# A change to a kernel

A Trainium2 kernel in raw Bass. Each change is traced through the code before it is run; then its result is given, and at the end why.

## The inputs

From the reference program:

~~~python
D_MODEL = 1024
BATCH = 1
SEQ = 256
DEPTH = 1
N_MIXERS = 2
ATT_HEADS = 8
ATT_HEAD_DIM = D_MODEL // ATT_HEADS
MOBA_BLOCK = 256
MOBA_TOPK = 3
MOBA_QUERY_CHUNK = 32
MLSTM_HEADS = 8
MLSTM_DV = D_MODEL // MLSTM_HEADS
MLSTM_DQK = MLSTM_DV // 2
MLSTM_CHUNK = 64
GATE_SOFTCAP = 15.0
D_FF = 4 * D_MODEL
RMS_EPS = 1e-6
N_ATTN_LAYERS = (DEPTH + N_MIXERS - 1) // N_MIXERS
N_MLSTM_LAYERS = DEPTH // N_MIXERS
DEPTH_2 = 2
N_A_LAYERS = DEPTH_2 // 2
N_B_LAYERS = DEPTH_2 - N_A_LAYERS
HGRN_EXPAND = 128
HGRN_HEADS = D_MODEL // HGRN_EXPAND
HGRN_DK = HGRN_EXPAND
HGRN_DV = D_MODEL // HGRN_HEADS
HGRN_D_KEY = HGRN_HEADS * HGRN_DK
HGRN_D_VAL = HGRN_HEADS * HGRN_DV
HGRN_CHUNK = 64
NSA_HEADS = 16
NSA_KV_HEADS = 4
NSA_GROUP = NSA_HEADS // NSA_KV_HEADS
NSA_HEAD_DIM = D_MODEL // NSA_HEADS
NSA_Q_WIDTH = NSA_HEADS * NSA_HEAD_DIM
N_BRANCH = 3
CMP_BLOCK = 32
CMP_STRIDE = 16
CMP_HIDDEN = 256
SEL_BLOCK = 64
N_SELECT = 16
WINDOW = 512
Q_BLOCK = 128
ROPE_THETA = 10000.0
def setup_inputs(seed=0):
    out = dict(first_inputs(seed))
    for name, value in second_inputs(seed + 1).items():
        if name != "x":
            out[name + "_2"] = value
    return out
def setup_inputs(seed=0):
    import zlib
    import numpy as np
    out = dict(_drawn_inputs(seed))
    spreads = {}
    factors = {'ada_b_2': 3.36,
     'norm_mix_2': 8.0,
     'norm_ffn_2': 8.0,
     'hgrn_out_norm_2': 8.0,
     'kv_ada_b_2': 8.0,
     'kv_norm_2': 28.311,
     'nsa_k_norm_2': 28.271,
     'cmp_pos_2': 34.426,
     'nsa_q_norm_2': 28.24}
    for name, (base, spread) in spreads.items():
        noise = np.random.default_rng([zlib.crc32(name.encode()), seed]).standard_normal(out[name].shape)
        drawn = base * np.exp(spread * noise) if base else spread * noise
        out[name] = __import__('jax').numpy.asarray(drawn.astype(out[name].dtype))
    for name, factor in factors.items():
        out[name] = (out[name] * factor).astype(out[name].dtype)
    return out
~~~

## The kernel

This version passes the check below. Parts that the changes do not touch are left out, as marked.

~~~python
from contextlib import ExitStack
import numpy as np
import concourse.bass as bass
from concourse import mybir
F32 = mybir.dt.float32
F32R = mybir.dt.float32r
BF16 = mybir.dt.bfloat16
ALU = mybir.AluOpType
ACT = mybir.ActivationFunctionType
AX = mybir.AxisListType.X
P = 128
T = 256
TT = T // P
D = 1024
KD = D // P
# ... lines 16 to 29 left out
Q_QKV = 0
Q_WO = Q_QKV + N_QKV
Q_FF1 = Q_WO + N_ACC
Q_HIN = Q_FF1 + N_FF1
Q_HOUT = Q_HIN + N_HIN
Q_F2A = Q_HOUT + N_ACC
# ... lines 36 to 48 left out
M_L0, M_L1, M_L2, M_KV, M_L3, M_END = 0, 6, 12, 18, 22, 28
# ... lines 50 to 58 left out
VR = {"mix_pre": 0, "ffn_pre": 8, "mix2": 16, "ffn2": 32, "kvn": 48, "pos": 56}
def constants():
    t = np.arange(P)
    ident = np.eye(P, dtype=np.float32)
    q, k = t[:, None], t[None, :]
    dist = np.concatenate([np.where(k <= q, k - q, NEG), k - (q + P) + 0 * q, np.where(k <= q, k - q, NEG)], 1)
    caus = np.concatenate([np.where(k <= q, 0, NEG), 0.0 * (k + q), np.where(k <= q, 0, NEG)], 1)
    ml = np.zeros((P, NL + 2, P), np.float32)
    mask = np.zeros((P, NL - 1, P // 2), np.float32)
    u, x = t[:, None], t[None, :]
    for i, m in enumerate(LEVELS):
        mid = x // (2 * m) * (2 * m) + m
        second = x >= mid
        ml[:, i] = np.where(second, (u >= mid) & (u <= x), (u > x) & (u < mid))
        if i:
            later = x[:, (x[0] // m) % 2 == 1]
            mask[:, i - 1] = (u // (2 * m) == later // (2 * m)) & (u < later // (2 * m) * (2 * m) + m)
    ml[:, NL] = u > x
    ml[:, NL + 1] = u <= x
    inv = 1.0 / (10000.0 ** (np.arange(0, DN, 2, dtype=np.float32) / np.float32(DN)))
    ang = np.arange(T, dtype=np.float32)[:, None] * inv[None, :].astype(np.float32)
    rope = np.stack([np.cos(ang), np.sin(ang)], 1).astype(np.float32)
    rope = rope.reshape(TT, P, 2 * (DN // 2)).transpose(1, 0, 2).reshape(P, -1)
    tok = np.arange(T).reshape(TT, P).T
    seen = (np.arange(NCMP) * CS + CB - 1)[None, None, :] <= tok[:, :, None]
    cmask = np.concatenate([np.where(seen, 0.0, NEG), np.full((P, TT, 1), NEG)], 2).reshape(P, -1)
    selv = np.zeros((P, 2, 8, 16), np.float32)
    for c in range(NCMP):
        for h in range(NKV):
            for hq in range(NH):
                if hq // NG == h:
                    selv[c * NKV + h, hq // 8, hq % 8, c] = 1
    bm = (t[:, None] // 16 == np.arange(8)[None, :]).astype(np.float32)
    f = lambda a: np.ascontiguousarray(a.reshape(P, -1), dtype=np.float32)
    return {
        "k_small": f(np.concatenate([ident, rope, cmask, seen.any(2), bm], 1)),
        "k_select": f(selv),
        "k_dist": f(np.concatenate([dist, caus], 1)),
        "k_levels": f(np.concatenate([ml.reshape(P, -1), mask.reshape(P, -1)], 1)),
    }
# ... lines 99 to 105 left out
def build(nc, a, out):
    with ExitStack() as ctx:
        def sb(name, shape, dt=F32):
            return ctx.enter_context(nc.sbuf_tensor(name, shape, dt))
        def sem(name):
            return ctx.enter_context(nc.semaphore(name))
        raw = sb("raw", [P, 4, 2048])
        whi = sb("whi", [P, 4, 2048], F32R)
        wlo = sb("wlo", [P, 4, 2048], F32R)
        adaw = sb("adaw", [P, 2, 2048])
        crow = sb("crow", [P, D])
        xhi = sb("xhi", [P, KD, T], F32R)
        xlo = sb("xlo", [P, KD, T], F32R)
        hhi = sb("hhi", [P, 4, T], F32R)
        hlo = sb("hlo", [P, 4, T], F32R)
# ... lines 121 to 128 stand in the diff
        stat = sb("stat", [P, 64])
        ss = stat[:, 0:2]
        rstd = stat[:, 2:4]
# ... lines 132 to 134 left out
        identb = sb("identb", [P, P], BF16)
        causb = sb("causb", [P, 384], BF16)
        AR = 16592
        arena = sb("arena", [P, AR])
        psum = ctx.enter_context(nc.psum_tensor("psum", [P, 8, 512], F32))
# ... lines 140 to 142 left out
        ident = cst("ident")
        def area(lo, *shape):
            n = int(np.prod(shape))
            v = arena[:, lo:lo + n]
            if len(shape) == 1:
                return v
            names = "abcde"[:len(shape)]
            return v.rearrange(f"p ({' '.join(names)}) -> p {' '.join(names)}", **{k: s for k, s in zip(names, shape)})
# ... lines 151 to 158 stand in the diff
        qkv = area(0, TT, 3 * D)
        qkT = area(6144, 2, 512)
        pb1 = area(7936, 2, 384)
# ... lines 162 to 233 left out
        raw_full = [sem(f"raw_full{s}") for s in range(4)]
        hi_ready = [sem(f"hi_ready{s}") for s in range(4)]
        lo_ready = [sem(f"lo_ready{s}") for s in range(4)]
        used = [sem(f"used{s}") for s in range(4)]
        ada_full = [sem(f"ada_full{s}") for s in range(2)]
# ... lines 239 to 246 stand in the diff
        p_sq, p_rstd, p_res = [sem("p_" + s) for s in ("sq", "rstd", "res")]
        evac_a, evac_d = sem("evac_a"), sem("evac_d")
        acc_done, acc_half = sem("acc_done"), sem("acc_half")
        half_hi, half_lo = sem("half_hi"), sem("half_lo")
        act_done, gate_done, h_turned, h_sq, h_hi, h_lo = [sem(s) for s in ("act_done", "gate_done", "h_turned", "h_sq", "h_hi", "h_lo")]
        bg_turned, bg_saved = sem("bg_turned"), sem("bg_saved")
        a_qk, a_qks, a_s, a_m, a_e, a_pt, a_pts, a_o, a_os = [sem("a_" + s) for s in ("qk", "qks", "s", "m", "e", "pt", "pts", "o", "os")]
        t_turned, t_hi, t_x = sem("t_turned"), sem("t_hi"), sem("t_x")
        lev_in, dist_in, bias_ready = sem("lev_in"), sem("dist_in"), sem("bias_ready")
        g_d, g_f = sem("g_d"), sem("g_f")
        r_qk, r_qks, r_e, r_ee, r_z, r_k, r_s, r_am, r_o, r_os = [
            sem("r_" + s) for s in ("qk", "qks", "e", "ee", "z", "k", "s", "am", "o", "os")]
        r_k7, r_c, r_cs = sem("r_k7"), sem("r_c"), sem("r_cs")
        g_hi, g_lo, ml_ready = sem("g_hi"), sem("g_lo"), sem("ml_ready")
        r_ms, r_rs, r_n = sem("r_ms"), sem("r_rs"), sem("r_n")
        nsa_in, norms_in = sem("nsa_in"), sem("norms_in")
        dve, actc, poolc = sem("dve_chain"), sem("act_chain"), sem("pool_chain")
        k_ = {n: sem("k_" + n) for n in ("even", "evens", "wgh", "wgl", "flat", "hid", "hidst", "hidT", "hids", "kc", "kcs", "sq", "rs", "kcd", "kct", "kcts",
                                         "vb", "vbs", "krope", "kT", "kTs", "g", "gts", "gT", "gs", "gm", "qsq", "ksq", "qT", "qTs", "qr0", "qr1", "qrT", "qrTs",
                                         "cs", "cm", "ce", "cp", "cT", "cTs", "co", "cos", "tables", "clear", "free", "mask")}
        w_s, w_m, w_e, w_pt, w_pts, w_o, w_os, w_sum, v_one = [sem("w_" + s) for s in ("s", "m", "e", "pt", "pts", "o", "os", "sum", "one")]
        out_done = sem("out_done")
# ... lines 269 to 295 left out
        def _(sp):
            def free_slot(s, n):
                if isinstance(n, int) and n == Q_CMP + 1:
                    sp.wait_ge(used[s], n)
                elif not isinstance(n, int) or n > 0:
                    wait(sp, hi_ready[s], n)
                    wait(sp, lo_ready[s], n)
            def wide(w, s, n, nb, width=512):
                free_slot(s, n)
                v = w.rearrange("(h kt p) n -> h p kt n", h=2, p=P)[s % 2]
                dst = raw[:, s, 0:4 * width].rearrange("p (k n) -> p k n", k=4)
                sp.dma_start(dst, v[:, :, bass.ds(nb * width, width)]).then_inc(raw_full[s], 32)
            def deep(w, s, n, g, kt=2):
# ... lines 309 to 311 left out
                sp.dma_start(dst, v[:, bass.ds(g * kt, kt), :]).then_inc(raw_full[s], 32)
            def gated(w, s, n, fb):
# ... lines 314 to 316 left out
                sp.dma_start(dst[:, :, 0:256], v[:, :, bass.ds(fb * 256, 256)]).then_inc(raw_full[s], 16)
                sp.dma_start(dst[:, :, 256:512], v[:, :, bass.ds(fb * 256 + FFN, 256)]).then_inc(raw_full[s], 16)
            def pair(w, s, n, c0, c1):
# ... lines 320 to 322 left out
                sp.dma_start(dst[:, :, 0:256], v[:, :, bass.ds(c0, 256)]).then_inc(raw_full[s], 16)
                sp.dma_start(dst[:, :, 256:512], v[:, :, bass.ds(c1, 256)]).then_inc(raw_full[s], 16)
            def ada(w, half, m, nb):
                if not isinstance(m, int) or m > 0:
                    sp.wait_ge(ada_used[half], m)
                dst = adaw[:, half, :].rearrange("p (c k) -> p c k", c=2)
                sp.dma_start(dst, w.rearrange("(c p) k -> p c k", p=P)[:, bass.ds(nb * 4 + 2 * half, 2), :]).then_inc(ada_full[half], 16)
# ... lines 330 to 343 stand in the diff
                    if t < N_QKV:
                        wide(w, s, t + Q_QKV, 2 * t + s // 2)
                    else:
                        deep(a["attn_w_o"][0], s, Q_WO, s)
# ... lines 348 to 435 left out
            for s, n in ((2, Q_KVB), (3, Q_KVB), (0, Q_CMP), (1, Q_CMP)):
                free_slot(s, n)
                j, half = (0, s - 2) if s > 1 else (1, s)
                sp.dma_start(raw[:, s, :].rearrange("p (k n) -> p k n", k=8),
                             a["cmp_w1_2"][j].rearrange("(g k p) n -> g p k n", g=2, p=P)[half]).then_inc(raw_full[s], 32)
# ... lines 441 to 450 left out
            for i in range(TT):
                for f in range(2):
                    c = slice(512 * f, 512 * f + 512)
                    sp.wait_ge(p_res, 10 + 2 * i + f + 1)
                    sp.dma_start(out[0].rearrange("(i p) d -> p i d", p=P)[:, i, c], res[:, i, c]).then_inc(out_done, 16)
            sp.wait_ge(out_done, 64)
        @block.gpsimd
# ... lines 458 to 463 stand in the diff
            def rsqrt(src, dst, tmp, n, mean, done):
                chain(gp.tensor_scalar(tmp, src, mean, EPS, ALU.mult, ALU.add))
                gp.tensor_tensor(dst, tmp, n, ALU.pow).then_inc(done, 1)
            def norm(j, i):
                pool.wait_ge(n_sq, 2 * j + i + 1)
                rsqrt(ss[:, i:i + 1], rstd[:, i:i + 1], stat[:, 40 + i:41 + i], mhalf[:, 0:1], 1.0 / D, n_rstd)
# ... lines 470 to 476 left out
            def pair_rsqrt(p):
                pool.wait_ge(r_ms, 2 * p + 2)
# ... lines 479 to 485 stand in the diff
            for i in range(TT):
                post(0, i)
            norms(1)
            pool.wait_ge(p_res, 2)
            gp.dma_start(gain_b[:], a["norm_ffn_post"][0].partition_broadcast(P)).then_inc(gain_in, 16)
# ... lines 491 to 494 left out
            gp.dma_start(lev, a["k_levels"]).then_inc(lev_in, 16)
            pool.wait_ge(n_x, 12)
            gp.memset(am[0], 0.0)
            gp.memset(am[1], 0.0).then_inc(pool_set, 1)
            pool.wait_ge(ada_used[0], A_HOUT)
            pool.wait_ge(ada_used[1], A_HOUT)
            for n in range(2 * HH):
# ... lines 502 to 510 left out
                if i == 0:
                    gp.tensor_tensor(ke7[h % 2], ee[0][:, NL, :], kT, ALU.mult).then_inc(r_k7, 1)
# ... lines 513 to 546 left out
            for g in range(2):
# ... lines 548 to 550 left out
                for j in range(2):
                    pos = vcol[:, VR["pos"] + 16 * j + 8 * g:VR["pos"] + 16 * j + 8 * g + 8]
# ... lines 553 to 570 left out
            for u in range(UNITS):
# ... lines 572 to 578 left out
                gp.tensor_tensor(o, o, og2[u % 2], ALU.add).then_inc(w_sum, 1)
            norms(5)
        @block.scalar
        def _(act):
            sc = nc.scalar
            chain = Chain(act, actc)
            unsent = [0] * 4
            def split(s, n, width=2048):
                act.wait_ge(raw_full[s], 32 * n + (32 - 32 * unsent[s]))
                if not isinstance(n, int) or n > 0:
                    act.wait_ge(used[s], n)
                if isinstance(n, int) and n == Q_HOUT:
                    act.wait_ge(norms_in, 16)
                    sc.mul(whi[:, s, :], raw[:, s, :], onb).then_inc(hi_ready[s], 1)
                else:
                    sc.copy(whi[:, s, 0:width], raw[:, s, 0:width]).then_inc(hi_ready[s], 1)
            def split_halves(n, u):
                act.wait_ge(raw_full[0], 32 * n + (32 - 32 * unsent[0]))
                act.wait_ge(used[0], n)
                sc.copy(whi[:, 0, 0:1024], raw[:, 0, 0:1024]).then_inc(half_hi, 1)
                sc.copy(whi[:, 0, 1024:2048], raw[:, 0, 1024:2048]).then_inc(hi_ready[0], 1)
            def norm_square(j, i):
                act.wait_ge(p_res, 2 * (j - 1) + i + 1)
# ... lines 602 to 608 stand in the diff
                if i == 0:
                    act.wait_ge(acc_done, k + 1)
                else:
                    act.wait_ge(used[3], ACC_END[k] + 1)
                sc.activation(junk[:, i, :], psum[:, 2 * i:2 * i + 2, :].rearrange("p b n -> p (b n)"), ACT.Square,
                              accum_out=stat[:, 36 + i:37 + i]).then_inc(p_sq, 1)
            def turn_high(k, b):
                act.wait_ge(t_turned, 4 * k + b + 1)
                sc.copy(xhi[:, 2 * b:2 * b + 2, :], psum[:, 4 + b, :].rearrange("p (k t) -> p k t", k=2)).then_inc(t_hi, 1)
            def turn(k):
                for b in range(4):
                    turn_high(k, b)
# ... lines 621 to 642 stand in the diff
                act.wait_ge(x_in[i], 16)
                sc.activation(y[:, i, :], res[:, i, :], ACT.Square, accum_out=ss[:, i:i + 1]).then_inc(n_sq, 1)
# ... lines 645 to 650 stand in the diff
            for h in range(H1):
                ins = sc.mul(slopeb[:, h, :], ident, 2.0 ** -(8.0 * (h + 1) / H1))
            ins.then_inc(bias_ready, 1)
            act.wait_ge(bias_ready, 1)
            def evac_scaled(t, p):
                act.wait_ge(used[2 * p + 1], t + (Q_QKV + 1))
                act.wait_ge(n_rstd, 1)
                sc.mul(qkv[:, 0, bass.ds(t * 1024 + p * 512, 512)], psum[:, 2 * p, :], rstd[:, 0:1]).then_inc(evac_a, 1)
            def qk_scale(h, bank):
# ... lines 660 to 663 left out
                sc.copy(qkT[:, h % 2, T:2 * T], psum[:, bank, T:2 * T]).then_inc(a_qks, 1)
# ... lines 665 to 695 left out
            norm_high(1, 0)
            post(0, 1)
            norm_square(1, 0)
            norm_high(1, 1)
# ... lines 700 to 706 stand in the diff
                for i in range(TT):
                    act.wait_ge(n_rstd, 2 + i + 1)
                    sc.activation(relu[:, i, :], psum[:, (0 if first else 4) + i, :], ACT.Relu, scale=rstd[:, i:i + 1]).then_inc(act_done, 1)
                split(1, t + (Q_FF1 + 1))
                split(2, t + Q_FF1)
                for b in range(2):
# ... lines 713 to 716 left out
                    if last and b == 1:
                        act.wait_ge(used[3], t + Q_FF1)
                    sc.copy(hhi[:, 2 * b:2 * b + 2, :], sq[:, 2 * b:2 * b + 2, :]).then_inc(h_hi, 1)
# ... lines 720 to 801 left out
            act.wait_ge(pool_set, 2)
# ... lines 803 to 821 left out
            def up_starts(q0, k, j):
# ... lines 823 to 825 left out
                norm_high(k, 0)
                norm_high(k, 1)
# ... lines 828 to 834 stand in the diff
                for i in range(TT):
                    sc.activation(sil[:, i, :], psum[:, (0 if first else 4) + i, 0:256], ACT.Silu).then_inc(act_done, 1)
# ... lines 837 to 844 left out
                sc.copy(hhi[:, h0:h0 + 2, :], psum[:, 6, :].rearrange("p (k t) -> p k t", k=2)).then_inc(h_hi, 1)
# ... lines 846 to 856 left out
            sc.copy(wgh[:, :, 0:48], wgs).then_inc(k_["wgh"], 1)
# ... lines 858 to 864 left out
            sc.copy(gT[0:48, :], psum[0:48, 4, 0:T]).then_inc(k_["gts"], 1)
# ... lines 866 to 966 left out
        def _(v):
            ve = nc.vector
            chain = Chain(v, dve)
            def split(s, n, width=2048):
                v.wait_ge(hi_ready[s], n + 1)
                if isinstance(n, int) and n == Q_HOUT:
                    v.wait_ge(norms_in, 16)
                    ve.scalar_tensor_tensor(wlo[:, s, :], raw[:, s, :], onb, whi[:, s, :].bitcast(F32), ALU.mult,
                                            ALU.subtract).then_inc(lo_ready[s], 1)
                else:
                    ve.tensor_tensor(wlo[:, s, 0:width], raw[:, s, 0:width], whi[:, s, 0:width].bitcast(F32),
                                     ALU.subtract).then_inc(lo_ready[s], 1)
            def split_halves(n, u):
                v.wait_ge(half_hi, u)
                ve.tensor_tensor(wlo[:, 0, 0:1024], raw[:, 0, 0:1024], whi[:, 0, 0:1024].bitcast(F32), ALU.subtract).then_inc(half_lo, 1)
                v.wait_ge(hi_ready[0], n + 1)
                ve.tensor_tensor(wlo[:, 0, 1024:2048], raw[:, 0, 1024:2048], whi[:, 0, 1024:2048].bitcast(F32),
                                 ALU.subtract).then_inc(lo_ready[0], 1)
            def ada(m, half):
                v.wait_ge(ada_full[half], 16 * m + 16)
                for j in range(2):
                    w = adaw[:, half, j * D:(j + 1) * D]
                    ins = ve.scalar_tensor_tensor(w, w, 1.0, crow[:], ALU.mult, ALU.mult,
                                                  accum_out=adacol[:, bass.ds(m * 4 + (2 * half + j), 1)])
                ins.then_inc(ada_used[half], 1)
            def mods(key, gain, upto, n=24):
# ... lines 993 to 999 stand in the diff
            def affine_cols(c, gain):
                chain(ve.tensor_copy(sh[:], adacol[:, c:c + 8]))
                chain(ve.scalar_tensor_tensor(gs[:], adacol[:, c + 8:c + 16], 1.0, vcol[:, gain:gain + 8], ALU.add, ALU.mult))
# ... lines 1003 to 1006 left out
            def normed_tile(k, j, i, shift=True):
                affine(k, j, i, 0, shift)
                affine(k, j, i, 1, shift)
# ... lines 1010 to 1016 stand in the diff
                    dst = xf[:, kt, i * P:(i + 1) * P]
                    if shift:
                        ins = ve.tensor_scalar(dst, src, gs[:, kt:kt + 1], sh[:, kt:kt + 1], ALU.mult, ALU.add)
                    else:
                        ins = ve.tensor_scalar(dst, src, gs[:, kt:kt + 1], None, ALU.mult)
                ins.then_inc(n_affine, 1)
            def low(k, i, g):
                v.wait_ge(n_hi, 4 * k + 2 * i + g + 1)
                c = slice(i * P, (i + 1) * P)
                ve.tensor_tensor(xlo[:, 4 * g:4 * g + 4, c], xf[:, 4 * g:4 * g + 4, c],
                                 xhi[:, 4 * g:4 * g + 4, c].bitcast(F32), ALU.subtract).then_inc(n_x, 1)
            def turn_low(k, b):
                v.wait_ge(t_hi, 4 * k + b + 1)
                ve.tensor_tensor(xlo[:, 2 * b:2 * b + 2, :], psum[:, 4 + b, :].rearrange("p (k t) -> p k t", k=2),
                                 xhi[:, 2 * b:2 * b + 2, :].bitcast(F32), ALU.subtract).then_inc(t_x, 1)
# ... lines 1032 to 1034 left out
            def evac(n, p, dst):
                v.wait_ge(used[2 * p + 1], n + 1)
                ve.tensor_copy(dst, psum[:, 2 * p + 1, 0:dst.shape[-1]]).then_inc(evac_d, 1)
            def gained(k, i):
# ... lines 1039 to 1041 left out
                else:
                    v.wait_ge(used[3], ACC_END[k] + 1)
# ... lines 1044 to 1046 left out
            def gated_half(k, i, f, slot=3):
# ... lines 1048 to 1052 left out
                else:
                    v.wait_ge(used[slot], ACC_END[k] + 1)
# ... lines 1055 to 1067 left out
                    added(i, 0, 1)
                    gated_half(k, i, 1)
                    added(i, 1, 2).then_inc(p_res, 1)
# ... lines 1071 to 1086 stand in the diff
            def qkv_step(t, first=False, last=False):
                def evac_scaled(p):
                    v.wait_ge(used[2 * p + 1], t + (Q_QKV + 1))
# ... lines 1090 to 1154 left out
            split(0, Q_FF1)
            split(1, Q_FF1)
            residual(0, 0)
            normed_tile(1, 1, 0, False)
            residual(0, 1)
# ... lines 1160 to 1166 stand in the diff
                    ada(m, 0)
                    ada(m, 1)
                split(1, t + (Q_FF1 + 1))
                if more is not None:
                    ada(more, 0)
                    ada(more, 1)
                split(2, t + Q_FF1)
                for b in range(2):
                    v.wait_ge(h_hi, 2 * t + b + 1)
                    ve.tensor_tensor(hlo[:, 2 * b:2 * b + 2, :], sq[:, 2 * b:2 * b + 2, :],
                                     hhi[:, 2 * b:2 * b + 2, :].bitcast(F32), ALU.subtract).then_inc(h_lo, 1)
# ... lines 1178 to 1236 left out
            def pick(h):
# ... lines 1238 to 1241 left out
                for l, m in enumerate(LEVELS[1:]):
                    src = s2[:, :, 64 + 64 * l:128 + 64 * l].rearrange("p i (j r) -> p i j r", r=m)
# ... lines 1244 to 1285 left out
            def split_one(n, c):
                if c == 0:
                    v.wait_ge(hi_ready[1], n + 1)
                w = slice(1024 * c, 1024 * c + 1024)
                ins = ve.tensor_tensor(wlo[:, 1, w], raw[:, 1, w], whi[:, 1, w].bitcast(F32), ALU.subtract)
                if c == 1:
                    ins.then_inc(lo_ready[1], 1)
            def up_starts(q0, k, j, g, m=None):
# ... lines 1294 to 1302 left out
                normed_tile(k, j, 1)
                gate_save(g, 2)
            up_starts(Q_F2A, 3, 3, 1, A_HOUT)
            def mlp2(t, q0, hb, gb, m=None, first=False, nxt=2048, last=False, end=False):
# ... lines 1307 to 1313 stand in the diff
                    ada(m, 1 if end else 0)
                for i in range(TT):
                    v.wait_ge(act_done, 2 * t + (gb + 16 + i + 1))
# ... lines 1317 to 1330 left out
                ve.tensor_tensor(hlo[:, h0:h0 + 2, :], psum[:, 6, :].rearrange("p (k t) -> p k t", k=2),
                                 hhi[:, h0:h0 + 2, :].bitcast(F32), ALU.subtract).then_inc(h_lo, 1)
# ... lines 1333 to 1510 left out
        def _(pe):
            te = nc.tensor
            def mm(dst, lhsT, rhs, start=True, stop=True, open_=False):
                return te.matmul(dst, lhsT, rhs, start=start, stop=stop, skip_group_check=open_)
            def three(dst, lhi, llo, s, c0, n, start, stop, open_=False):
                wh, wl = whi[:, s, c0:c0 + n], wlo[:, s, c0:c0 + n]
                mm(dst, lhi, wh, start, False, open_)
# ... lines 1518 to 1526 stand in the diff
                x = y if j > 1 else res
                for kt in range(KD):
                    g, q = kt // 4, kt % 4
                    ins = te.transpose(psum[:, 4 + 2 * i + g, q * P:(q + 1) * P], x[:, i, kt * P:(kt + 1) * P], ident)
                    if q == 3:
                        ins.then_inc(n_turned, 1)
            def keep(n, bank):
                for _ in range(n):
                    mm(psum[:, bank, 0:384], identb[:], causb[:])
# ... lines 1536 to 1544 left out
            def item_ready(s, n):
                pe.wait_ge(lo_ready[s], n + 1)
            def project(n, g, width=512, fresh=None, between=None, last=None):
                for p in range(2):
# ... lines 1549 to 1551 left out
                    for half in range(2):
                        s = 2 * p + half
                        item_ready(s, n)
                        for i in range(TT):
                            if fresh is not None and p == 0:
                                pe.wait_ge(n_x, 4 * fresh + 2 * i + half + 1)
# ... lines 1558 to 1562 left out
            def project_part(n, p, half, i, width=512):
                s = 2 * p + half
                for k in range(4):
                    kt = 4 * half + k
                    ins = three(psum[:, 2 * p + i, 0:width], xhi[:, kt, i * P:(i + 1) * P], xlo[:, kt, i * P:(i + 1) * P],
                                s, k * width, width, kt == 0, kt == KD - 1)
                if i == TT - 1:
                    ins.then_inc(used[s], 1)
                return ins
# ... lines 1572 to 1586 left out
            def accumulate(n, turned, gated=None, late=None, next_norm=None, early_high=False, second=None):
# ... lines 1588 to 1629 left out
                for i in range(TT):
                    for f in range(2):
                        for s in (2, 3):
# ... lines 1633 to 1640 left out
                            if i == 1 and f == 1:
                                ins.then_inc(used[s], 1)
                            elif s == 3:
                                ins.then_inc(acc_done if f else acc_half, 1)
            def gate(key, k, bank=4):
                pe.wait_ge(aff_ready, ("order", 0, 1, "kv", 2, 3).index(key))
                wait(pe, bg_saved, k)
                for kt in range(KD):
                    c = LCOL[key] + 16 + kt
                    ins = mm(psum[:, bank + kt // 4, (kt % 4) * P:(kt % 4 + 1) * P], adacol[:, c:c + 1].to_broadcast([P, P]), ident)
                ins.then_inc(bg_turned, 1)
# ... lines 1652 to 1676 stand in the diff
                    for i in range(TT):
                        ins = te.transpose(psum[:, bank, j * T + i * P:j * T + (i + 1) * P],
                                           qkv[:, i, j * D + h * DH1:j * D + (h + 1) * DH1], ident)
                ins.then_inc(a_qk, 1)
            def head_scores(g, bank):
# ... lines 1682 to 1685 left out
                mm(psum[:, bank, P:384], x[:, P:T], x[:, T:2 * T], False, True, True).then_inc(a_s, 1)
# ... lines 1687 to 1756 left out
            def up_halves(n, u):
                for c in range(2):
                    if c == 0:
                        pe.wait_ge(half_lo, u)
                    else:
                        item_ready(0, n)
                    for i in range(TT):
                        for k in (2 * c, 2 * c + 1):
                            ins = three(psum[:, 4 + i, :], xhi[:, k, i * P:(i + 1) * P], xlo[:, k, i * P:(i + 1) * P],
                                        0, k * 512, 512, k == 0, False)
                ins.then_inc(used[0], 1)
# ... lines 1768 to 1772 left out
            def last_down(n, kts, h0=0, slots=(2, 3)):
                for i in range(TT):
                    for f in range(2):
                        for j, s in enumerate(slots):
# ... lines 1777 to 1782 left out
                            if i == 1 and f == 1:
                                ins.then_inc(used[s], 1)
                            elif j == 1:
                                ins.then_inc(acc_done if f else acc_half, 1)
            def down(n, kts, slots=(2, 3)):
                for s in slots:
# ... lines 1789 to 1795 left out
                    ins.then_inc(used[s], 1)
            def hidden1(t):
                pe.wait_ge(act_done, 2 * t + 2)
                for b in range(2):
                    for q in range(2):
                        for i in range(TT):
                            kt = 2 * b + q
# ... lines 1803 to 1809 stand in the diff
            def step1(t, begun=False):
                if not begun:
                    up(t + Q_FF1)
                pe.wait_ge(h_lo, 2 * t)
                down(t + (Q_FF1 - 1), 2)
# ... lines 1815 to 1835 left out
            def exponents(n):
# ... lines 1837 to 1841 left out
                parts = [(0, MLr[:, 0:512]), (512, MLr[:, 512:1024])] if i == 0 else [(0, MLr[:, 0:512]), (512, MLr[:, 512:896]), (896, MLx)]
# ... lines 1843 to 1912 left out
            def mlp2(q0, hb, gb, j, fresh, gated, gates, more=False):
                def step(t, begun=False):
                    if not begun:
                        up(t + q0)
                    pe.wait_ge(h_lo, t + hb)
# ... lines 1918 to 1924 stand in the diff
                open_acc()
                step(1, True)
# ... lines 1927 to 1942 left out
            keep(12, 6)
            for i in range(TT):
                for half in range(2):
                    item_ready(half, Q_NQ)
                    pe.wait_ge(n_x, 16 + 2 * i + half + 1)
# ... lines 1948 to 1954 stand in the diff
                    ins = mm(psum[:, 4, 0:T], w[:, k, :], x[:, k, :], k == 0 and n == 0, k == KD - 1 and n == 2)
            ins.then_inc(k_["g"], 1)
            for i in range(TT):
                for half in range(2):
                    item_ready(2 + half, Q_NQ)
# ... lines 1960 to 1968 left out
            for i in range(TT):
                for half in range(2):
                    item_ready(half, Q_KVA)
                    pe.wait_ge(n_x, 20 + 2 * i + half + 1)
# ... lines 1973 to 1981 left out
            pe.wait_ge(k_["gs"], 1)
# ... lines 1983 to 2134 left out
            def late_ob(b):
                pe.wait_ge(w_sum, 2 * NKV if b == 3 else 2 * NKV - 2)
                pe.wait_ge(w_os, UNITS)
# ... lines 2138 to 2155 stand in the diff
    build(nc, args, out)
    r = run(nc, [arrays], core_ids=[0])
    return r.results[0]["out_0"]
~~~

## The check

Each version is built for the chip and then run in the instruction-level simulator with its race detector on. The run must end, and the outputs must be finite and agree with the reference within bounds. A version can fail by a data race, a semaphore race, a deadlock, NaN or inf, wrong values, a read of memory that it has not written, or a refusal by the build. The simulator fills memory that was never written with NaN and refuses most reads of bytes that still belong to an earlier tile.

## Change 1, to the kernel above

~~~diff
--- before.py
+++ after.py
@@ -121,8 +121,8 @@
         res = sb("res", [P, TT, D])
         gain_b = sb("gain_b", [P, D])
         small = sb("small", [P, SMALL_W])
-        vcol = sb("vcol", [P, 88])
-        bcol = sb("bcol", [P, 4 * M_END])
+        cols = sb("cols", [P, 88 + 4 * M_END])
+        vcol, bcol = cols[:, 0:88], cols[:, 88:88 + 4 * M_END]
         adacol = sb("adacol", [P, 4 * M_END])
         gs = sb("gs", [P, KD])
         sh = sb("sh", [P, KD])
@@ -151,8 +151,6 @@
         y = area(AR - 4096, TT, D)
         xf = area(AR - 2048, KD, T)
         junk = area(8192, TT, D)
-        vrow1 = area(11600, P)
-        vrow2 = area(11728, P)
         dist = area(7936, 768)
         distb = area(11860, 192).bitcast(BF16)
         slopeb = area(7168, 512).bitcast(BF16).rearrange("p (h t) -> p h t", t=P)
@@ -239,8 +237,8 @@
         ada_used = [sem(f"ada_used{s}") for s in range(2)]
         c_in = sem("c_in")
         consts_in, x_in, vec_in = sem("consts_in"), [sem(f"x_in{i}") for i in range(TT)], sem("vec_in")
-        mix_in, mix_turned, gs_ready = sem("mix_in"), sem("mix_turned"), sem("gs_ready")
-        vec_turned, vec_saved, c_ready, pool_set = sem("vec_turned"), sem("vec_saved"), sem("c_ready"), sem("pool_set")
+        xt_in, first_in = [sem(f"xt_in{h}") for h in range(2)], [sem(f"first_in{s}") for s in range(2)]
+        c_ready, pool_set = sem("c_ready"), sem("pool_set")
         gain_in = sem("gain_in")
         n_sq, n_rstd, n_y, n_turned, n_affine, n_hi, n_x = [sem("n_" + s) for s in ("sq", "rstd", "y", "turned", "affine", "hi", "x")]
         aff_ready = sem("aff_ready")
@@ -330,14 +328,20 @@
             def ada_block(m, half):
                 w, m0 = (a["kv_ada_w_2"], M_KV) if M_KV <= m < M_L3 else (a["ada_w_2"][m // 6 if m < M_KV else 3], 6 * (m // 6) if m < M_KV else M_L3)
                 ada(w, half, m, m - m0)
-            sp.dma_start(small[:], a["k_small"]).then_inc(consts_in, 16)
+            w = a["attn_w_qkv"][0]
+            quarters = w.rearrange("(h c k p) n -> h c p k n", h=2, c=2, p=P)
+            for s in range(2):
+                for c in range(2):
+                    sp.dma_start(raw[:, s, 1024 * c:1024 * c + 1024].rearrange("p (k n) -> p k n", k=2),
+                                 quarters[s][c][:, :, 0:512]).then_inc(raw_full[s] if c else first_in[s], 32 if c else 16)
+                    if c == 0:
+                        sp.dma_start(xf[:, 4 * s:4 * s + 4, :], a["x_turned"][:, 4 * s:4 * s + 4, :]).then_inc(xt_in[s], 16)
+            wide(w, 2, 0, 1)
             for i in range(TT):
                 sp.dma_start(res[:, i, :], a["x"][0].rearrange("(i p) d -> p i d", p=P)[:, i, :]).then_inc(x_in[i], 16)
-            r = a["norm_mix_pre"].rearrange("l (k p) -> (l k) p", p=P)
-            sp.dma_start(vrow1[0:8, :], r).then_inc(mix_in, 16)
-            w = a["attn_w_qkv"][0]
-            for s in range(4):
-                wide(w, s, 0, s // 2)
+            sp.dma_start(crow[:], a["c_2"][0].partition_broadcast(P)).then_inc(c_in, 16)
+            wide(w, 3, 0, 1)
+            sp.dma_start(small[:], a["k_small"]).then_inc(consts_in, 16)
             sp.dma_start(dist, a["k_dist"]).then_inc(dist_in, 16)
             for t in range(1, N_QKV + 1):
                 for s in range(4):
@@ -458,6 +462,8 @@
         def _(pool):
             gp = nc.gpsimd
             chain = Chain(pool, poolc)
+            gp.memset(identb[:], 1.0)
+            gp.memset(causb[:], 1.0)
             gp.memset(mhalf, -0.5)
             chain(gp.memset(zrow[:], 0.0))
             pool.nop().then_inc(pool_set, 1)
@@ -479,7 +485,6 @@
                 x = [hs4[:, w, :, 2 * p:2 * p + 2] for w in range(3)]
                 rsqrt(x[0], x[1], x[2], mhalf[:, 0:4].rearrange("p (i h) -> p i h", i=TT), 1.0 / DK, r_rs)
             norms(0)
-            gp.dma_start(crow[:], a["c_2"][0].partition_broadcast(P)).then_inc(c_in, 16)
             with nc.allow_non_contiguous_dma(reason="one column"):
                 gp.dma_start(onb, a["hgrn_out_norm_2"][0].rearrange("(p o) -> p o", o=1)).then_inc(norms_in, 16)
             gp.dma_start(gain_b[:], a["norm_mix_post"][0].partition_broadcast(P)).then_inc(gain_in, 16)
@@ -602,7 +607,7 @@
                 sc.activation(y[:, i, :], res[:, i, :], ACT.Square, accum_out=ss[:, i:i + 1]).then_inc(n_sq, 1)
             def norm_high(k, i):
                 for g in range(2):
-                    act.wait_ge(n_affine, 4 * k + 2 * i + g + 1)
+                    act.wait_ge(n_affine, 4 * k + 2 * i + g - 3)
                     c = slice(i * P, (i + 1) * P)
                     sc.copy(xhi[:, 4 * g:4 * g + 4, c], xf[:, 4 * g:4 * g + 4, c]).then_inc(n_hi, 1)
             def post(k, i):
@@ -621,22 +626,24 @@
             def evac(n, p, dst):
                 act.wait_ge(used[2 * p + 1], n + 1)
                 sc.copy(dst, psum[:, 2 * p, 0:dst.shape[-1]]).then_inc(evac_a, 1)
-            for name, src in (("ffn_pre", a["norm_ffn_pre"]), ("mix2", a["norm_mix_2"]), ("ffn2", a["norm_ffn_2"])):
-                r = src.rearrange("l (k p) -> (l k) p", p=P)
-                sc.dma_start(vrow1[VR[name]:VR[name] + r.shape[0], :], r).then_inc(vec_in, 16)
-            sc.dma_start(vrow1[VR["kvn"]:VR["kvn"] + 8, :], a["kv_norm_2"].rearrange("(k p) -> k p", p=P)).then_inc(vec_in, 16)
-            sc.dma_start(vrow1[VR["pos"]:VR["pos"] + 32, :],
-                         a["cmp_pos_2"].rearrange("j (a r) d -> (j a) (r d)", r=2)).then_inc(vec_in, 16)
-            sc.dma_start(vrow2[0:72, :], a["ada_b_2"][0:3].rearrange("l (k p) -> (l k) p", p=P)).then_inc(vec_in, 16)
-            sc.dma_start(vrow2[72:88, :], a["kv_ada_b_2"].rearrange("(k p) -> k p", p=P)).then_inc(vec_in, 16)
-            sc.dma_start(vrow2[88:112, :], a["ada_b_2"][3:4].rearrange("l (k p) -> (l k) p", p=P)).then_inc(vec_in, 16)
-            split(0, Q_QKV)
-            norm_high(0, 0)
-            split(1, Q_QKV)
-            norm_high(0, 1)
-            act.wait_ge(vec_turned, 1)
-            sc.copy(vcol[:], psum[:, 2, 0:88]).then_inc(vec_saved, 1)
-            sc.copy(bcol[:], psum[:, 2, 128:128 + 112]).then_inc(vec_saved, 1)
+            sc.dma_start(cols[:], a["columns"]).then_inc(vec_in, 16)
+            def first_high(g, c):
+                for q in (2 * c, 2 * c + 1):
+                    kt = 4 * g + q
+                    ins = sc.mul(xhi[:, kt, :], xf[:, kt, :], vcol[:, kt:kt + 1])
+                ins.then_inc(n_hi, 1)
+            for s in range(2):
+                act.wait_ge(first_in[s], 16)
+                sc.copy(whi[:, s, 0:1024], raw[:, s, 0:1024]).then_inc(half_hi, 1)
+                act.wait_ge(vec_in, 16)
+                act.wait_ge(xt_in[s], 16)
+                first_high(s, 0)
+                if s == 0:
+                    first_high(s, 1)
+                act.wait_ge(raw_full[s], 32)
+                sc.copy(whi[:, s, 1024:2048], raw[:, s, 1024:2048]).then_inc(hi_ready[s], 1)
+                if s == 1:
+                    first_high(s, 1)
             for s in (2, 3):
                 split(s, Q_QKV)
             for i in range(TT):
@@ -645,6 +652,8 @@
             act.wait_ge(c_in, 16)
             sc.activation(crow[:], crow[:], ACT.Silu).then_inc(c_ready, 1)
             act.wait_ge(dist_in, 16)
+            act.wait_ge(consts_in, 16)
+            act.wait_ge(used[0], 1)
             sc.copy(distb, dist[:, 0:384])
             sc.copy(causb[:], dist[:, 384:768])
             sc.copy(identb[:], ident)
@@ -700,7 +709,7 @@
             norm_square(1, 1)
             def mlp1(t, first=False, last=False):
                 if first:
-                    split_halves(t + (Q_FF1 + 1), 1)
+                    split_halves(t + (Q_FF1 + 1), 3)
                 else:
                     split(0, t + (Q_FF1 + 1))
                 act.wait_ge(used[1], t + (Q_FF1 + 1))
@@ -828,7 +837,7 @@
             up_starts(Q_F2A, 3, 3)
             def mlp2(t, q0, hb, first=False, nxt=2048, last=False, end=False):
                 if first:
-                    split_halves(t + (q0 + 1), 2 if q0 == Q_F2A else 3)
+                    split_halves(t + (q0 + 1), 4 if q0 == Q_F2A else 5)
                 elif not last:
                     split(0, t + (q0 + 1), nxt)
                 act.wait_ge(used[1], t + (q0 + 1))
@@ -993,7 +1002,7 @@
                 c = LCOL[key]
                 v.wait_ge(ada_used[0], upto)
                 v.wait_ge(ada_used[1], upto)
-                v.wait_ge(vec_saved, 2)
+                v.wait_ge(vec_in, 16)
                 ve.tensor_tensor(adacol[:, c:c + n], adacol[:, c:c + n], bcol[:, c:c + n], ALU.add).then_inc(aff_ready, 1)
                 v.wait_ge(aff_ready, ("order", 0, 1, "kv", 2, 3).index(key))
                 affine_cols(c, gain)
@@ -1010,7 +1019,7 @@
                 low(k, i, 0)
                 low(k, i, 1)
             def affine(k, j, i, g, shift=True):
-                v.wait_ge(n_turned, 4 * j + 2 * i + g + 1)
+                v.wait_ge(n_turned, 4 * j + 2 * i + g - 3)
                 for q in range(4):
                     kt = 4 * g + q
                     src = psum[:, 4 + 2 * i + g, q * P:(q + 1) * P]
@@ -1071,16 +1080,21 @@
             def gate_save(k, bank=4):
                 v.wait_ge(bg_turned, k + 1)
                 ve.tensor_copy(gain_b[:, :], psum[:, bank:bank + 2, :].rearrange("p b n -> p (b n)")).then_inc(bg_saved, 1)
-            v.wait_ge(mix_turned, 1)
-            chain(ve.tensor_copy(gs[:], psum[:, 0, 0:8]))
-            v.nop().then_inc(gs_ready, 1)
-            affine(0, 0, 0, 0, False)
-            affine(0, 0, 0, 1, False)
-            split(0, Q_QKV)
-            low(0, 0, 0)
-            low(0, 0, 1)
-            split(1, Q_QKV)
-            normed_tile(0, 0, 1, False)
+            def first_low(g, c):
+                v.wait_ge(n_hi, 2 * g + c + 1)
+                for q in (2 * c, 2 * c + 1):
+                    kt = 4 * g + q
+                    ins = ve.scalar_tensor_tensor(xlo[:, kt, :], xf[:, kt, :], vcol[:, kt:kt + 1], xhi[:, kt, :].bitcast(F32),
+                                                  ALU.mult, ALU.subtract)
+                ins.then_inc(n_x, 1)
+            for s in range(2):
+                v.wait_ge(half_hi, s + 1)
+                ve.tensor_tensor(wlo[:, s, 0:1024], raw[:, s, 0:1024], whi[:, s, 0:1024].bitcast(F32), ALU.subtract).then_inc(half_lo, 1)
+                first_low(s, 0)
+                v.wait_ge(hi_ready[s], 1)
+                ve.tensor_tensor(wlo[:, s, 1024:2048], raw[:, s, 1024:2048], whi[:, s, 1024:2048].bitcast(F32),
+                                 ALU.subtract).then_inc(lo_ready[s], 1)
+                first_low(s, 1)
             for s in (2, 3):
                 split(s, Q_QKV)
             v.wait_ge(c_ready, 1)
@@ -1160,7 +1174,7 @@
             normed_tile(1, 1, 1, False)
             def mlp1(t, m=None, more=None, first=False):
                 if first:
-                    split_halves(t + (Q_FF1 + 1), 1)
+                    split_halves(t + (Q_FF1 + 1), 3)
                 else:
                     split(0, t + (Q_FF1 + 1))
                 if m is not None:
@@ -1307,7 +1321,7 @@
                 if m is not None and end:
                     ada(m, 0)
                 if first:
-                    split_halves(t + (q0 + 1), 2 if q0 == Q_F2A else 3)
+                    split_halves(t + (q0 + 1), 4 if q0 == Q_F2A else 5)
                 elif not last:
                     split(0, t + (q0 + 1), nxt)
                 if m is not None:
@@ -1518,9 +1532,7 @@
                 mm(dst, lhi, wl, False, False, open_)
                 return mm(dst, llo, wh, False, stop, open_)
             def norm(j, i):
-                if j == 0:
-                    pe.wait_ge(x_in[i], 16)
-                elif j == 1:
+                if j == 1:
                     pe.wait_ge(p_res, i + 1)
                 else:
                     pe.wait_ge(n_y, 2 * (j - 2) + i + 1)
@@ -1652,25 +1664,26 @@
             def open_acc():
                 for b in range(4):
                     mm(psum[:, b, :], zrow[0:1, 0:P], zrow[0:1, :], True, False, True)
-            pe.wait_ge(consts_in, 16)
-            norm(0, 0)
-            pe.wait_ge(mix_in, 16)
-            te.transpose(psum[:, 0, 0:8], vrow1[0:8, :], ident[0:8, 0:8]).then_inc(mix_turned, 1)
-            norm(0, 1)
-            pe.wait_ge(vec_in, 16 * 8)
-            te.transpose(psum[:, 2, 0:88], vrow1[0:88, :], ident[0:88, 0:88])
-            te.transpose(psum[:, 2, 128:240], vrow2[0:112, :], ident[0:112, 0:112]).then_inc(vec_turned, 1)
-            pe.wait_ge(gs_ready, 1)
-            for i in range(TT):
-                for half in range(2):
-                    item_ready(half, Q_QKV)
-                    pe.wait_ge(n_x, 2 * i + half + 1)
-                    project_part(Q_QKV, 0, half, i)
-            pe.wait_ge(vec_saved, 2)
+            pe.wait_ge(pool_set, 1)
+            keep(26, 6)
+            for half in range(2):
+                for c in range(2):
+                    if c == 0:
+                        pe.wait_ge(half_lo, half + 1)
+                    else:
+                        item_ready(half, Q_QKV)
+                    pe.wait_ge(n_x, 2 * half + c + 1)
+                    for i in range(TT):
+                        for k in (2 * c, 2 * c + 1):
+                            kt = 4 * half + k
+                            ins = three(psum[:, i, :], xhi[:, kt, i * P:(i + 1) * P], xlo[:, kt, i * P:(i + 1) * P],
+                                        half, k * 512, 512, kt == 0, kt == KD - 1)
+                ins.then_inc(used[half], 1)
             for half in range(2):
                 item_ready(2 + half, Q_QKV)
                 for i in range(TT):
                     project_part(Q_QKV, 1, half, i)
+            pe.wait_ge(consts_in, 16)
             pe.wait_ge(pool_set, 1)
             def qk_turn(h, bank):
                 for j in range(2):
@@ -1803,7 +1816,7 @@
                             ins = te.transpose(psum[:, 6 + b, q * T + i * P:q * T + (i + 1) * P], relu[:, i, kt * P:(kt + 1) * P], ident)
                     ins.then_inc(h_turned, 1)
             up_tiles(Q_FF1, 1, 1)
-            up_halves(Q_FF1 + 1, 1)
+            up_halves(Q_FF1 + 1, 3)
             hidden1(0)
             up(Q_FF1 + 1, (1,))
             open_acc()
@@ -1918,7 +1931,7 @@
                     down(t + (q0 - 1), 1)
                     mlp2_hidden(t, gb)
                 up_tiles(q0, j, fresh, gated, gates)
-                up_halves(q0 + 1, 2 if more else 3)
+                up_halves(q0 + 1, 4 if more else 5)
                 mlp2_hidden(0, gb)
                 up(q0 + 1, (1,))
                 pe.wait_ge(bg_saved, gates + 1)
@@ -1948,7 +1961,7 @@
                     project_part(Q_NQ, 0, half, i)
                     if i == 0 and half == 0:
                         norm(4, 1)
-            pe.wait_ge(n_affine, 22)
+            pe.wait_ge(n_affine, 18)
             pe.wait_ge(k_["wgl"], 1)
             for k in range(KD):
                 for n, (w, x) in enumerate(((wgh, xhi), (wgh, xlo), (wgl, xhi))):
@@ -2138,18 +2151,26 @@
                 turn_part(b, ob2.rearrange("p i h d -> p i (h d)"))
             accumulate(Q_NOUT, 2, late=late_ob, early_high=True)
             mlp2(Q_F2B, HT_F2B, 2 * N_FF2, 5, 6, 3, 3)
-_INS = ["x", "norm_mix_pre", "norm_mix_post", "norm_ffn_pre", "norm_ffn_post", "w_up", "w_down", "attn_w_qkv", "attn_w_o",
-        "c_2", "ada_w_2", "ada_b_2", "norm_mix_2", "norm_ffn_2", "hgrn_w_in_2", "hgrn_out_norm_2", "hgrn_w_out_2",
-        "kv_ada_w_2", "kv_ada_b_2", "kv_norm_2", "nsa_w_kv_2", "nsa_k_norm_2", "cmp_pos_2", "cmp_w1_2", "cmp_w2_2",
+_INS = ["x", "norm_mix_post", "norm_ffn_post", "w_up", "w_down", "attn_w_qkv", "attn_w_o",
+        "c_2", "ada_w_2", "hgrn_w_in_2", "hgrn_out_norm_2", "hgrn_w_out_2",
+        "kv_ada_w_2", "nsa_w_kv_2", "nsa_k_norm_2", "cmp_w1_2", "cmp_w2_2",
         "nsa_w_q_2", "nsa_q_norm_2", "nsa_w_out_2", "ffn_w_in_2", "ffn_w_out_2"]
 _TURNED = ("ada_w_2", "kv_ada_w_2")
+def laid_out(inputs):
+    ada_b = np.asarray(inputs["ada_b_2"])
+    parts = [np.asarray(inputs[n]).reshape(-1, P) for n in ["norm_mix_pre", "norm_ffn_pre", "norm_mix_2", "norm_ffn_2", "kv_norm_2", "cmp_pos_2"]]
+    parts += [ada_b[0:3].reshape(-1, P), np.asarray(inputs["kv_ada_b_2"]).reshape(-1, P), ada_b[3].reshape(-1, P)]
+    return {
+        "columns": np.ascontiguousarray(np.concatenate(parts, 0).T),
+        "x_turned": np.ascontiguousarray(np.asarray(inputs["x"])[0].T.reshape(KD, P, T).transpose(1, 0, 2)),
+    }
 def kernel(**inputs):
     import concourse.bacc as bacc
     from concourse.bass_utils import run_bass_kernel_spmd as run
     nc = bacc.Bacc("TRN2", target_bir_lowering=False, num_devices=1, dynamic_dma_scratch_size=2048)
     arrays, args = {}, {}
     given = {n: np.ascontiguousarray(np.swapaxes(inputs[n], -1, -2) if n in _TURNED else inputs[n]) for n in _INS}
-    for name, x in {**given, **constants()}.items():
+    for name, x in {**given, **laid_out(inputs), **constants()}.items():
         arrays["in_" + name] = x
         args[name] = nc.dram_tensor("in_" + name, x.shape, mybir.dt.from_np(x.dtype), kind="ExternalInput").ap()
     out = nc.dram_tensor("out_0", (1, T, D), F32, kind="ExternalOutput").ap()
~~~

### Trace

1. Inventory, in diff order.
- `cols` replaces `vcol` and `bcol`; `vrow1`/`vrow2` go. Semaphores `mix_in`, `mix_turned`, `gs_ready`, `vec_turned`, `vec_saved` go; `xt_in[2]`, `first_in[2]` arrive.
- SP: quarter loads of `raw` slots 0 and 1, `x_turned` into `xf`, `crow` moved here, `small` later.
- Pool: memsets of `identb`, `causb`; the `crow` DMA goes.
- ACT: `n_affine` offset; one `columns` DMA; `first_high`; waits on `consts_in`, `used[0]`; `split_halves` numbers 3, 4, 5.
- DVE: `vec_in` in `mods`; `n_turned` offset; `first_low`; numbers 3, 4, 5.
- PE: no norm 0, no vector transposes; `keep(26, 6)`; a quarter-wise first projection into banks 0 and 1; `up_halves` 3, 4, 5; `n_affine` 18.
- Host: `laid_out`, shorter `_INS`.

2. `cols` is 88 + 4*28 = 200 columns, as wide as the two old buffers. Host rows: `norm_mix_pre` 8 at 0, `norm_ffn_pre` 8 at 8, `norm_mix_2` 16 at 16, `norm_ffn_2` 16 at 32, `kv_norm_2` 8 at 48, `cmp_pos_2` 32 at 56, ending at 88. These match `VR`. The old pos view `(j a) (r d)` with r=2 is plain order, the same as `reshape(-1, P)`. Biases: 72 + 16 + 24 = 112, in the old `vrow2` order. The transpose puts each 128-row on partitions. Layout agrees.

3. `x_turned[p, k, t]` is `x[t, 128k + p]`, the layout that transposes into `xf` would give. `xf` spans 14544..16592; `y` spans 12496..14544, so the Square output of norm 0 does not touch it. `dist` (7936..8704) is also apart.

4. Quarter loads. `(h c k p)` over 1024 rows gives k=2; `quarters[s][c]` covers k-tiles 4s+2c and 4s+2c+1, into `raw[:, s, 1024c:]`. The old `wide` put k-tile 4s+kt at column 512*kt, so positions agree. `first_in[s]` gets 16, `raw_full[s]` gets 32: item 1 in `split` then expects 64, and SP adds 32 for it. Slots 2 and 3 use `wide(..., 1)`, the former `s // 2`. Closed.

5. May SP refill slot 0 early? `free_slot` waits `hi_ready[0]` and `lo_ready[0]` at 1. Both increment on the second half only, after the first-half instruction on the same engine. The Trainium skill gives ACT and DVE queues as strict FIFO, and the pass over both halves precedes the increment. No early refill.

6. First loop, s=0. ACT: `first_in[0]` 16, copy, `half_hi` 1; then `vec_in`, `xt_in[0]`, `first_high(0,0)` gives `n_hi` 1, `first_high(0,1)` gives 2; then `raw_full[0]`, `hi_ready[0]` 1. DVE: `half_hi` 1, subtract, `half_lo` 1; `n_hi` 1, `n_x` 1; `hi_ready[0]`, `lo_ready[0]` 1; `n_hi` 2, `n_x` 2. s=1: `n_hi` 3 before the second weight half, 4 after it; DVE reaches `n_x` 4. No cycle: ACT waits only for DMAs here.

7. Does DVE read `vcol`, `xf` or `raw` without its own DMA wait? In `first_low` it waits `n_hi`, incremented by ACT after `vec_in` and `xt_in[s]`; its `raw` reads follow `half_hi`/`hi_ready` after ACT's DMA waits. The chain of semaphores orders all three. Each `sc.mul` takes a [P,1] scale and the `scalar_tensor_tensor` a [P,1] pointer scalar, both SBUF, legal forms. Arithmetic: high part of x*g, then x*g minus high, with `rstd` still applied at evacuation.

8. PE projection. For half 0, c 0: `half_lo` 1, `n_x` 1, banks i = 0 and 1, kt 0 and 1, start at kt 0. c 1: `lo_ready[0]`, `n_x` 2, kt 2 and 3. Half 1 ends with kt 7 as stop. The two open groups are in different banks, so one start flag cannot clear the other's bits. Columns `k * 512` with k = 0..3 match `raw`. `used[half]` increments once per half, as before.

9. `keep(26, 6)` reads `identb` and `causb` after `pool_set` 1. Is that count after the memsets? The nop follows `chain(gp.memset(zrow...))`, whose completion is awaited. The Trainium skill warns that Pool cores do not hold each other back between instructions, but each core does its own share in order and completion needs all eight, so a complete `zrow` memset covers the earlier memsets. The values are 1.0, finite; bank 6 results are not read in the printed startup.

10. Then ACT overwrites both buffers. It waits `used[0]` 1, which comes after the keeps in PE order; matmuls complete in program order. It also waits `consts_in` before reading `ident`. Could this stall? Of ACT's own work, `used[0]` needs only that of s=0, issued earlier. Closed.

11. Shifted counts. Norm 0 formerly added 4 to `n_turned` and 4 to `n_affine`. k=1, i=0, g=0: 4+0+0-3 = 1, the first increment now. j=1 likewise 1. A middle trip, k=3, i=1, g=1: 12+2+1-3 = 12, formerly 16. The literal 22 becomes 18. `n_hi` and `n_x` keep 4 from startup, so `low`, `pe.wait_ge(n_x, 16 + ...)` and Pool's 12 stand. Any other wait on `n_turned` or `n_affine` would lie in left-out lines.

12. `half_hi`/`half_lo` start with 2, so the three later uses are 3, 4, 5. ACT and DVE `mlp1` use 3, `mlp2` 4 for `Q_F2A` else 5; PE 3, then `4 if more else 5`. Consistent on all three engines.

13. Removed waits. PE no longer waits `x_in`; ACT does before Square, and `n_sq` → Pool → `n_rstd` plus ACT's evacuation pass that order to PE, then DVE's residual. `xf` rewritten by DVE in `affine(1,...)`: ACT's last reads precede `n_hi` 4, which DVE awaited. PE's `consts_in` now precedes its first `ident` use, `qk_turn`. `vec_saved` in `mods` becomes `vec_in`. `crow` has no other writer before `c_in`, and ACT waits 16.

14. Forecast: no fault found. The riskiest new access is ACT's overwrite of `identb`/`causb` under the warm-up matmuls, closed by `act.wait_ge(used[0], 1)`. The remaining doubt is an unshifted count in left-out lines. The version should pass.

Verdict before the run: it passes the check (chance of passing: 85 in 100).

### Result

The version passed the check. It also gave the right result on a Trainium2 chip.

## Why change 1 passed

A near version failed with a semaphore race:

~~~text
SemaphoreRace: Activation (I-943) waits for semaphore $127 first_in >= 16, which can be met by SP (I-52) (incremented it to 16) and also by SP (I-55) (incremented it to 32): on hardware the wait may pass after either.
~~~

From that version to this one:

~~~diff
--- before.py
+++ after.py
@@ -238,5 +238,5 @@
         c_in = sem("c_in")
         consts_in, x_in, vec_in = sem("consts_in"), [sem(f"x_in{i}") for i in range(TT)], sem("vec_in")
-        xt_in, first_in = [sem(f"xt_in{h}") for h in range(2)], sem("first_in")
+        xt_in, first_in = [sem(f"xt_in{h}") for h in range(2)], [sem(f"first_in{s}") for s in range(2)]
         c_ready, pool_set = sem("c_ready"), sem("pool_set")
         gain_in = sem("gain_in")
@@ -334,5 +334,5 @@
                 for c in range(2):
                     sp.dma_start(raw[:, s, 1024 * c:1024 * c + 1024].rearrange("p (k n) -> p k n", k=2),
-                                 quarters[s][c][:, :, 0:512]).then_inc(raw_full[s] if c else first_in, 32 if c else 16)
+                                 quarters[s][c][:, :, 0:512]).then_inc(raw_full[s] if c else first_in[s], 32 if c else 16)
                     if c == 0:
                         sp.dma_start(xf[:, 4 * s:4 * s + 4, :], a["x_turned"][:, 4 * s:4 * s + 4, :]).then_inc(xt_in[s], 16)
@@ -634,5 +634,5 @@
                 ins.then_inc(n_hi, 1)
             for s in range(2):
-                act.wait_ge(first_in, 16 * s + 16)
+                act.wait_ge(first_in[s], 16)
                 sc.copy(whi[:, s, 0:1024], raw[:, s, 0:1024]).then_inc(half_hi, 1)
                 act.wait_ge(vec_in, 16)
@@ -654,4 +654,5 @@
             act.wait_ge(dist_in, 16)
             act.wait_ge(consts_in, 16)
+            act.wait_ge(used[0], 1)
             sc.copy(distb, dist[:, 0:384])
             sc.copy(causb[:], dist[:, 384:768])
~~~

The easiest place to break is the four quarter loads. Both `c == 0` quarters are issued by SP without a wait between them, so both may be in flight when ACT starts. The line that holds is `.then_inc(raw_full[s] if c else first_in[s], 32 if c else 16)`, matched by `act.wait_ge(first_in[s], 16)`: each `first_in[s]` has one increment and one wait.

The near version used one `first_in` and waited for `16 * s + 16`. The message says the wait for 16 can be met by SP I-52 (to 16) or I-55 (to 32). These are the first quarters of slot 0 and slot 1, since in the near version only the two `c == 0` loads increment `first_in`, and the second is the third DMA after the first. The rule comes from the message and from the Trainium skill's DMA page: completion is not FIFO per issuing engine, and two DMAs in flight on one semaphore can fill each other's count. The wait for 16 could then pass while part of slot 0 is stale, and ACT would copy it into `whi`. That harm on a chip was not run.

The printed diff also adds `act.wait_ge(used[0], 1)`. The message does not concern that line: it keeps ACT's overwrite of `causb` and `identb` behind the warm-up matmuls that read them.

The rest agrees: `n_hi` and `n_x` still reach 4, and the `half_hi` and `half_lo` numbers rise by the two new increments to 3, 4 and 5.

The trace in hindsight. The forecast was right. Step 4 came closest to the deciding lines: it counted `first_in[s]` at 16 and `raw_full[s]` at 32, but did not ask whether two quarters in flight could share a count, so the real risk was recorded and not argued. Steps 10 and 14 took the overwrite of `identb` and `causb` as the riskiest access; the wait they rely on is the other line that the near version lacked, but not the one that its message reports. Steps 6, 11 and 12 recounted `n_hi`, `n_turned`, `n_affine`, `half_hi` and `half_lo`. The doubt in steps 11 and 14 about unshifted counts in left-out lines rested on unseen code; the pass settles it for the simulator, and the right result on the chip agrees.

To carry over. When one load is split into DMAs that are in flight together, check that each piece waited for alone has its own semaphore; rising thresholds on a shared one do not say which piece has landed.
